# A change to a kernel

A Trainium2 kernel in raw Bass. Each change is traced through the code before it is run; then its result is given, and at the end why.

## The inputs

From the reference program:

~~~python
D_MODEL = 1024
BATCH = 1
SEQ = 512
DEPTH = 2
MLA_HEADS = 8
MLA_NOPE = 64
MLA_ROPE = 32
MLA_V = 64
Q_LORA = 384
KV_LORA = 256
MLA_WIDTH = MLA_HEADS * MLA_V
DIL_PAIRS = ((128, 1), (512, 4), (2048, 16))
DIL_GROUPS = 3
DIL_HEADS = 8
DIL_HD = 64
DIL_WIDTH = DIL_HEADS * DIL_HD
ROT_DIM = DIL_HD // 4
MIX_WIDTH = MLA_WIDTH + DIL_WIDTH
ROPE_THETA = 500000.0
Q_BLOCK = 128
EPS = 1e-6
IN_SPLITS = (Q_LORA, KV_LORA, MLA_ROPE, MLA_WIDTH, 3 * DIL_GROUPS * DIL_WIDTH, DIL_WIDTH)
IN_WIDTH = Q_LORA + KV_LORA + MLA_ROPE + MLA_WIDTH + 3 * DIL_GROUPS * DIL_WIDTH + DIL_WIDTH
GRID_W = 64
CTX_LEN = 256
N_Q_HEADS = 8
N_KV_HEADS = 2
HEAD_DIM = 64
Q_PER_KV = N_Q_HEADS // N_KV_HEADS
ATTN_WIDTH = N_Q_HEADS * HEAD_DIM
KV_WIDTH = N_KV_HEADS * HEAD_DIM
ROPE_THETA_2 = 10000.0
POOL_WINDOWS = (2, 4, 8, 16)
POOL_GROUP = 128
POOL_WIDTH = POOL_GROUP * len(POOL_WINDOWS)
SG_GROUPS = 4
SG_GROUP_WIDTH = 128
SG_CHUNK = 128
SG_WIDTH = SG_GROUPS * SG_GROUP_WIDTH
CONV_K = 3
def setup_inputs(seed=0):
    out = dict(first_inputs(seed))
    for name, value in second_inputs(seed + 1).items():
        if name != "x":
            out[name + "_2"] = value
    return out
def setup_inputs(seed=0):
    import zlib
    import numpy as np
    out = dict(_drawn_inputs(seed))
    spreads = {}
    factors = {'norm_g': 8.0,
     'q_norm_g': 8.0,
     'kv_norm_g': 8.0,
     'ctx_2': 5.451,
     'q_gain_2': 8.0,
     'k_gain_2': 8.0,
     'sg_gain_2': 4.651,
     'router_g_b_2': 20.897,
     'router_e_b_2': 22.484,
     'sg_b_2': 3.356}
    for name, (base, spread) in spreads.items():
        noise = np.random.default_rng([zlib.crc32(name.encode()), seed]).standard_normal(out[name].shape)
        drawn = base * np.exp(spread * noise) if base else spread * noise
        out[name] = __import__('jax').numpy.asarray(drawn.astype(out[name].dtype))
    for name, factor in factors.items():
        out[name] = (out[name] * factor).astype(out[name].dtype)
    return out
~~~

## The kernel

This version passes the check below. Parts that the changes do not touch are left out, as marked.

~~~python
import concourse.bass as bass
import numpy as np
from concourse import mybir
from contextlib import ExitStack
F32 = mybir.dt.float32
BF16 = mybir.dt.bfloat16
I32 = mybir.dt.int32
ALU = mybir.AluOpType
ACT = mybir.ActivationFunctionType
AX = mybir.AxisListType
ds = bass.ds
P = 128
S, D = 512, 1024
NT, KD = S // P, D // P
# ... lines 15 to 27 left out
WRAP = 16
# ... lines 29 to 42 left out
PIECES = 5
PIECE_COL = (0, 3 * D, MODW, MODW + 3 * D, 2 * MODW)
GATE_COL = (2 * D, 5 * D, MODW + 2 * D, MODW + 5 * D)
X_AT, XN_AT, W_AT, ARENA_AT = 0, 4096, 8192, 32768
POOL_WORDS = 46176
def first_block(nc, d, keep, stack, sems):
# ... lines 49 to 51 left out
    def sb(name, shape, dt=F32):
        return stack.enter_context(nc.sbuf_tensor(name, shape, dt))
    def sem(name):
        return sems.enter_context(nc.semaphore(name))
# ... lines 56 to 116 left out
    parts = at(W_AT + 7168, PIECES * 64)
# ... lines 118 to 191 left out
    QK_SLOT = (((1, 0, 1, 2), (2, 0, 2, 2), (1, 0, 1, 3)), ((2, 0, 2, 3), (1, 0, 1, 4), (2, 0, 2, 4)),
# ... lines 193 to 199 left out
    if True:
        @on("sync")
        def _(sp):
# ... lines 203 to 206 left out
            def queries_keys(L, hp, g):
                slot, at, loaded, _ = QK_SLOT[hp][g]
# ... lines 209 to 225 left out
            for L in range(DEPTH):
                base = PA * L
                if L:
                    sp.wait_ge(pa_ready, base - PA + PA_GB + 4)
                    load(0, d["w_cq"][L], KD * 384)
                gate_cols(d["w_ga"][L, 0])
                if L:
                    sp.wait_ge(pa_ready, base - 1)
                load(1, d["w_ckv"][L], KD * 288)
                sp.dma_start(ukv_v[0], d["w_ukv"][L, 0]).then_inc(spare_loaded, 16)
                if L:
                    sp.wait_ge(pa_ready, base)
# ... lines 238 to 248 left out
                sp.wait_ge(pa_ready, base + PA_CKV)
                load(0, d["w_uq"][L], 3 * 1024)
                rows_out(0)
                sp.wait_ge(pa_ready, base + PA_V0)
                queries_keys(L, 0, 0)
                rows_out(1)
                sp.wait_ge(pa_ready, base + PA_VM)
# ... lines 256 to 258 left out
                sp.wait_ge(pa_ready, base + pa_qk(0, 0, 1) + 1)
                queries_keys(L, 0, 2)
                rows_out(3)
                sp.wait_ge(pa_ready, base + PA_MLA[1])
# ... lines 263 to 267 left out
                sp.wait_ge(pa_ready, base + pa_qk(0, 1, 1) + 1)
                queries_keys(L, 1, 0)
                sp.wait_ge(pa_ready, base + PA_MLA[2])
                gate_cols(d["w_ga"][L, 2])
                sp.wait_ge(pa_ready, base + PA_MLA[2] + 4)
                load(0, d["w_v"][L, 1], KD * 256)
                sp.wait_ge(pa_ready, base + pa_qk(0, 2, 1) + 1)
                queries_keys(L, 1, 1)
                sp.wait_ge(pa_ready, base + PA_MLA[3])
                gate_cols(d["w_ga"][L, 3])
                sp.wait_ge(pa_ready, base + pa_qk(1, 0, 1) + 1)
                queries_keys(L, 1, 2)
                sp.wait_ge(pa_ready, base + PA_MLA[3] + 3)
                gate_cols(d["w_gb"][L, 2])
                for hp in (1, 2):
                    sp.wait_ge(pa_ready, base + pa_qk(hp, 1 if hp == 1 else 0, 1) + 1)
                    queries_keys(L, hp + 1, 0)
                    if hp == 2:
                        sp.wait_ge(pa_ready, base + PA_NEAR_V[1][3] + 1)
                        sp.dma_start(ring[2][:, 2048:4096].rearrange("p (j n) -> p j n", j=2),
                                     d["w_gb"][L, 0:2].rearrange("j p n -> p j n")).then_inc(spare_loaded, 16)
                    sp.wait_ge(pa_ready, base + pa_qk(hp, 1, 1) + 1)
                    queries_keys(L, hp + 1, 1)
                    sp.wait_ge(pa_ready, base + pa_qk(hp, 2, 1) + 1)
                    queries_keys(L, hp + 1, 2)
                    sp.wait_ge(pa_ready, base + pa_v(hp, 3) + 1)
# ... lines 294 to 298 left out
                sp.wait_ge(pa_ready, base + pa_qk(3, 1, 1) + 1)
                load(OUT_SLOT[0], d["w_out"][L, 0], KD * 512)
                sp.wait_ge(pa_ready, base + pa_v(3, 3) + 1)
                load(0, d["w_gb"][L, 3], KD * P)
                sp.wait_ge(pa_ready, base + PA_GB + 2)
# ... lines 304 to 327 left out
        def _(pool):
            mod_v = d["mod_w"].rearrange("l (k p) n -> l p k n", p=P)
            def first(ap):
# ... lines 331 to 343 left out
            def pair(layer, col, out, row, n):
# ... lines 345 to 347 left out
                for b in range(2):
                    multiply(b, row, 16 * n + 16)
                    pool.dma_start(d["macc"][:, ds(out + b * MCH, MCH)], macc[:, b]).then_inc(m_stored, 16)
# ... lines 351 to 360 left out
            pool.dma_start(ys, qtab[:].rearrange("p (o h) n -> p o (h n)", o=1).to_broadcast(list(ys.shape))).then_inc(ys_filled, 16)
            pool.wait_ge(ys_filled, 16)
        @on("tensor")
        def _(pe):
# ... lines 365 to 491 left out
            def all_copied(L, events):
                for parity in range(2):
                    last = [n for n in events if (PA * L + n) % 2 == parity]
                    if last:
                        pe.wait_ge(*copied_of(PA * L + max(last)))
# ... lines 497 to 664 left out
        def _(act):
# ... lines 666 to 808 left out
        def _(dve):
# ... lines 810 to 815 left out
            def roped(part, cos, sin, half):
                sizes = [n for _, n in part.ap][1:]
# ... lines 818 to 836 left out
            def hT_half(L, t):
# ... lines 838 to 840 left out
                nc.vector.tensor_tensor(hT[:, 4:KD, tile(t)], psT[:, 1, :].rearrange("p (k n) -> p k n", k=4),
                                        gain.to_broadcast([P, 4, P]), ALU.mult).then_inc(turned_copied[1], 1)
# ... lines 843 to 1055 left out
            for i, (scale, gain) in enumerate(((8, C_N1), (104, C_N1), (32, C_N2), (56, C_N1 + KD), (80, C_N2 + KD))):
# ... lines 1057 to 1071 left out
POOL_W = (2, 4, 8, 16)
PAD = POOL_W[-1] // 2
EXPERTS, EG, D_EXP = 16, 4, 256
# ... lines 1075 to 1104 stand in the diff
    gB = gB_flat[:, 0:8 * S].rearrange("p (a n) -> p a n", a=8)
    psA, psT, psSO = (keep[n] for n in ("psA", "psT", "psSO"))
    psS, psO = psSO[:, 0:2, :], psSO[:, 2:4, :]
    def sb(name, shape, dt=F32):
        return stack.enter_context(nc.sbuf_tensor(name, shape, dt))
    def sem(name):
        return sems.enter_context(nc.semaphore(name))
# ... lines 1112 to 1115 left out
    wreg = pool_mem[:, W_AT:W_AT + 16384]
# ... lines 1117 to 1139 left out
    qT2 = wreg[:, 12288:14336].rearrange("p (j n) -> p j n", j=4)
    kT2, zeros2 = wreg[:, 14336:14336 + KEYS_2], wreg[:, 15360:15360 + KEYS_2]
# ... lines 1142 to 1153 left out
    ysb = wreg[:, 4096:6144].rearrange("p (b n) -> p b n", b=2)
    sg, hid, hidT = (wreg[:, a:a + 2 * D_EXP].rearrange("p (b n) -> p b n", b=2) for a in (2048, 2560, 3072))
    comb_rows = wreg[:, 3584:4096].rearrange("p (t n) -> p t n", t=NT)
    xg = wreg[:, 0:2048].rearrange("p (b n) -> p b n", b=2)
# ... lines 1158 to 1165 stand in the diff
    tab_at = 2048
    second_w = flat_mix[:, tab_at:tab_at + (NT - 1) * P].rearrange("p (t n) -> p t n", t=NT - 1)
    tab_free = [tab_at]
    def table(*shape):
        n = 1
        for x in shape:
            n *= x
        tab_free[0] += n
        v = flat_mix[:, tab_free[0] - n:tab_free[0]]
# ... lines 1175 to 1187 stand in the diff
    first2, where = table(NT, EG), table(TOP * NT)
    assert tab_free[0] <= 4096
    w_q, w_kv, w_p = (wreg[:, a:a + KD * n].rearrange("p (k n) -> p k n", k=KD) for a, n in ((0, 512), (4096, 256), (8192, 512)))
    def wslot(at, n=512, k=KD):
        return wreg[:, at:at + k * n].rearrange("p (k n) -> p k n", k=k)
# ... lines 1193 to 1200 left out
    rtb = sb("rtb", [P, DEPTH, EG + EXPERTS])
# ... lines 1202 to 1210 left out
    lg = sb("lg", [P, NT, EG + EXPERTS])
    gmax = sb("gmax", [P, NT])
    gexp = sb("gexp", [P, NT, EG])
    gsum = sb("gsum", [P, NT])
    ghot = sb("ghot", [P, NT, EG])
    ehot = sb("ehot", [P, 2, NT, EG])
    esel = sb("esel", [P, NT, EG])
    eexp = sb("eexp", [P, NT, EG])
    left = sb("left", [P, NT])
    prod = sb("prod", [P, NT, EG, EG])
    wts = sb("wts", [P, TOP, NT])
    rbias = prod[:, :, :, :].rearrange("p t a b -> p (t a b)")[:, 0:DEPTH * 20]
    N2_SHIFT = (24, 72)
    idx = sb("idx", [P, EXPERTS + OVER], I32)
    idx1 = sb("idx1", [P, 4], I32)
    slots = sb("slots", [P, TOP * NT], I32)
    plan = sb("plan", [P, EXPERTS + OVER + 1], I32)
    waited = keep["waited"]
    xf_ready, gates_loaded, mb_loaded, mod_ready, gates_biased, gb_ready, gb_copied, wi_loaded, cx_loaded, c_rms = (
        keep[n] for n in ("xf_ready", "gates_loaded", "mb_loaded", "mod_ready", "gates_biased", "gb_ready", "gb_copied", "wi_loaded",
# ... lines 1231 to 1266 left out
    plan_ready = sem("plan_ready")
# ... lines 1268 to 1275 left out
    idx_moved = sem("idx_moved")
    xg_loaded = [sem(f"xg_loaded{b}") for b in range(2)]
# ... lines 1278 to 1310 left out
    keep.update(w_q=w_q, w_kv=w_kv, w_p=w_p, cx=cx, mbrow=mbrow)
# ... lines 1312 to 1340 left out
    def modulated_low(act, first, t, mul, shift):
        act.wait_ge(t_ready, first + 2 * t + 1)
# ... lines 1343 to 1349 left out
    def modulated_high(dve, first, t, mul, shift, lows):
        dve.wait_ge(t_ready, first + 2 * t + 2)
# ... lines 1352 to 1367 left out
    keep.update(turn_tile=turn_rows_of, square_tile=square_tile, square_context=square_context, modulated_low=modulated_low,
                modulated_high=modulated_high, norm_residual=norm_residual)
    if True:
        @on("sync")
        def _(sp):
# ... lines 1373 to 1388 left out
            def expert_of(u):
                r = USES[u]
                return slice(r, r + 1) if r < STATIC else ds(ranked_expert(sp, r), 1)
            def load_gate_up(l, u, e):
                b = u % EXP_BUFS
                if u >= EXP_BUFS:
                    sp.wait_ge(gu_ready, (RUNS + 1) * l + RUN_OF[USES[u - EXP_BUFS]] + 1)
                sp.dma_start(gu_w[b], rows(d["w_gu"][l][e])).then_inc(exp_loaded[b], 16)
            def load_down(l, u, e):
                b = u % EXP_BUFS
                if u >= EXP_BUFS:
                    sp.wait_ge(yc_half[1], RUNS * l + RUN_OF[USES[u - EXP_BUFS]] + 1)
                sp.dma_start(down_w[b], rows(d["w_dn"][l][e])).then_inc(exp_loaded[b], 16)
            def load_experts(l, norm):
# ... lines 1403 to 1405 left out
                sp.dma_start(flat_mix[:, tab_at:tab_at + TABW], d["moe_tab"]).then_inc(mt_loaded, 16)
                for t in range(NT):
# ... lines 1408 to 1417 stand in the diff
                if l == 0:
                    sp.wait_ge(yc_half[1], SLOT3_RUN + 1)
                    load_odd(0)
                sp.wait_ge(plan_ready, 2 * l + 2)
                n = overflow(sp)
                sp.wait_ge(yc_half[1], RUNS * l + RUNS)
                with sp.Fori(0, 1) as z:
                    with sp.If(z < n):
                        with sp.Fori(0, OVER) as m:
                            with sp.If(m < n):
                                e = sp.value_load(plan[0:1, ds(m + EXPERTS, 1)], min_val=0, max_val=EXPERTS - 1)
                                sp.wait_ge(ov_stored[l], 16 * m + 16)
                                sp.sem_inc(waited, 1)
                                sp.dma_start(gu_w[0], rows(d["w_gu"][l][ds(e, 1)])).then_inc(ov_w[l], 16)
                                sp.dma_start(down_w[0], rows(d["w_dn"][l][ds(e, 1)])).then_inc(ov_w[l], 16)
# ... lines 1433 to 1475 left out
        def _(pool):
# ... lines 1477 to 1485 left out
            for g, w in enumerate(POOL_W):
# ... lines 1487 to 1497 left out
                nc.gpsimd.tensor_tensor(pbuf[:, g, PAD:PAD + S], sums[:, b, 0:S], pbuf[:, g, PAD:PAD + S],
                                        ALU.subtract).then_inc(pooled, 1)
            def experts(l):
# ... lines 1501 to 1513 stand in the diff
                        pool.indirect_dma_start(xg[lo:hi, b, :], None, d["xs"], bass.IndirectOffsetOnAxis(where_from, 0))\
                            .then_inc(xg_loaded[b], 16)
# ... lines 1516 to 1519 left out
                pool.wait_ge(plan_ready, 2 * l + 1)
# ... lines 1521 to 1523 left out
                pool.wait_ge(plan_ready, 2 * l + 2)
# ... lines 1525 to 1527 left out
                with pool.Fori(0, 1) as z:
                    with pool.If(z < n):
                        with pool.Fori(0, OVER) as m:
                            with pool.If(m < n):
                                pool.wait_ge(ov_index[l], 2)
                                nc.gpsimd.tensor_copy(idx1[:, 0:1], idx[:, ds(m + EXPERTS, 1)]).then_inc(ov_moved[l], 1)
# ... lines 1534 to 1550 left out
        def _(pe):
# ... lines 1552 to 1576 left out
            def out_product(l, halves):
                for w, wait in halves:
# ... lines 1579 to 1622 left out
            def experts(l):
# ... lines 1624 to 1637 left out
                for s in range(TOP * NT):
                    if s % NT == 0:
                        pe.wait_ge(pos_ready, TOP * l + s // NT + 1)
# ... lines 1641 to 1646 left out
                def turn_rows(c, first=False):
                    b = c % 2
                    pe.wait_ge(xg_loaded[b], GATHERED[b] * l + 16 * sum(len(PARTS[i]) for i in range(b, c + 1, 2)))
                    for half in range(2):
                        if not first:
# ... lines 1652 to 1655 left out
                def gate_up_first(ks):
# ... lines 1657 to 1660 left out
                        pe.wait_ge(xt_done[k // 4], (RUNS + 3) * l + k % 4 + 1)
                        m = nc.tensor.matmul(psA[:, 0, :], xgT[:, 0, k, :], gu_w[0][:, k, :],
                                             start=(k == 0), stop=(k == KD - 1))
# ... lines 1664 to 1670 stand in the diff
                    b = c % 2
                    for half in range(2):
# ... lines 1673 to 1679 stand in the diff
                def turn_hidden(c, b):
                    pe.wait_ge(hid_ready, RUNS * l + c + 1)
                    for k in range(2):
                        m = nc.tensor.transpose(psS[:, b, tile(k)], hid[:, b, tile(k)], ident[:])
                    m.then_inc(ht_ready, 1)
                def down(c):
                    b = c % 2
                    pe.wait_ge(ht_copied, RUNS * l + c + 1)
                    for half in range(2):
# ... lines 1689 to 1695 stand in the diff
                        m.then_inc(yc_half[half], 1)
                turn_rows(0, first=True)
# ... lines 1698 to 1700 left out
                def last_gate(c, ks):
                    b = c % 2
                    if ks[0] == 0:
                        for half in range(2):
# ... lines 1705 to 1711 stand in the diff
                        m.then_inc(gu_ready, 1)
# ... lines 1713 to 1719 stand in the diff
                for c in range(RUNS - 2):
                    turn_rows(c + 2)
# ... lines 1722 to 1731 left out
                pe.wait_ge(plan_ready, 2 * l + 2)
                n = overflow(pe)
                with pe.Fori(0, 1) as z:
                    with pe.If(z < n):
                        pe.wait_ge(ov_index[l], 1)
                        for s in range(TOP * NT):
# ... lines 1738 to 1947 left out
        def _(act):
# ... lines 1949 to 1957 left out
            def experts(l, mul, shift):
                def logits_out(t):
                    act.wait_ge(r_ready, R_TURNED[t] + 2 * NT * l)
                    nc.scalar.activation(logits_turned[:, t % 2, :], psS[:, t % 2, 0:P], ACT.Copy).then_inc(r_scalar, 1)
# ... lines 1962 to 1985 left out
                def output(c, b):
                    act.wait_ge(yc_copied, 2 * RUNS * l + 2 * c + 2)
                    act.dma_start(d["ys"][ROWS[c]:ROWS[c] + P, :], ysb[:, b, :]).then_inc(y_stored[b], 16)
# ... lines 1989 to 1998 left out
                act.wait_ge(plan_ready, 2 * l + 2)
                n = overflow(act)
                with act.Fori(0, 1) as z:
                    with act.If(z < n):
                        with act.Fori(0, OVER) as i:
                            with act.If(i < n):
# ... lines 2005 to 2015 left out
                                act.dma_start(d["ys"][ds(i * P + OVER_AT, P), :], ysb[:, 0, :]).then_inc(ov_stored[l], 16)
                act.wait_ge(comb_turned, l + 1)
                nc.scalar.activation(combT, psT[:, 0, :], ACT.Copy).then_inc(comb_copied, 1)
# ... lines 2019 to 2107 left out
        def _(dve):
            def modulated(first, out, width, mul, shift, ks):
                for k in ks:
                    dve.wait_ge(t_ready, first + k + 1)
                    nc.vector.tensor_scalar(out[:, k, :], psT[:, (first + k) % 2, 0:width], amul[:, mul, k:k + 1],
# ... lines 2113 to 2116 left out
            def col(x, n=EG):
                return x.rearrange("p (t o) -> p t o", o=1).to_broadcast([P, NT, n])
            def add_output(l, mul, shift, lows):
                if l == 0:
                    dve.wait_ge(o2_ready, PAIRS)
                    nc.vector.tensor_tensor(fold_logits, ident[:, 0:20], ident[:, 32:52], ALU.add)
                    for j in (2, 3):
                        dve.drain()
                        nc.vector.tensor_tensor(fold_logits, fold_logits, ident[:, 32 * j:32 * j + 20], ALU.add)
                    nc.vector.memset(rtw_flat[:, DEPTH * KD * 20:], 0.0)
                    dve.drain()
                    dve.sem_inc(r_vector, 1)
                for t in range(NT):
                    if t:
                        norm_residual(dve, N_MOE[l], t - 1)
                        modulated_high(dve, T_N2[l], t - 1, mul, None, lows)
# ... lines 2133 to 2158 left out
            def each(x, n):
                return x.rearrange("p (s o) -> p s o", o=1).to_broadcast([P, x.shape[-1], n])
            def along(x, m, n):
                return x.rearrange("p (o n) -> p o n", o=1).to_broadcast([P, m, n])
            def route(l):
# ... lines 2164 to 2169 left out
                nc.vector.tensor_tensor(gexp[:], lg[:, :, 0:EG], col(gmax[:]), ALU.subtract).then_inc(r_exp, 1)
# ... lines 2171 to 2184 left out
                nc.vector.tensor_tensor(eexp[:], esel[:], col(gmax[:]), ALU.subtract).then_inc(r_exp, 1)
# ... lines 2186 to 2201 left out
                for i in range(TOP):
                    nc.vector.tensor_tensor(sel[:, i, :].rearrange("p (t g e) -> p t g e", t=NT, g=EG),
                                            ehot[:, i].rearrange("p t (o e) -> p t o e", o=1).to_broadcast([P, NT, EG, EG]),
# ... lines 2205 to 2207 left out
                nc.vector.tensor_tensor(tok_hot, by_slot, each(tokid, EXPERTS), ALU.mult)
                dve.wait_ge(cnt_ready, l + 1)
                for i in range(TOP):
# ... lines 2211 to 2213 left out
                nc.vector.tensor_reduce(where, here, AX.X, ALU.add)
                dve.drain()
                for i in range(TOP):
                    own_slots = slice(NT * i, NT * i + NT)
                    nc.vector.scalar_tensor_tensor(slot_hot[:, own_slots, :], along(iota, NT, P), float(P), each(where[:, own_slots], P),
                                                   ALU.add, ALU.is_equal).then_inc(pos_ready, 1)
# ... lines 2220 to 2231 stand in the diff
                nc.vector.tensor_reduce(rank, square, AX.X, ALU.add)
                dve.drain()
                nc.vector.tensor_tensor(square, along(rank, EXPERTS, EXPERTS), each(eno, EXPERTS), ALU.is_equal)
                dve.drain()
                nc.vector.tensor_tensor(square, square, along(eno, EXPERTS, EXPERTS), ALU.mult)
                dve.drain()
                nc.vector.tensor_reduce(perm, square, AX.X, ALU.add)
                dve.drain()
                nc.vector.tensor_copy(plan[:, 0:EXPERTS], perm)
                dve.drain()
# ... lines 2242 to 2263 stand in the diff
                    nc.vector.tensor_reduce(incl, out, AX.X, ALU.add)
                    dve.drain()
                    out = big[:, 0:OVER * EXPERTS].rearrange("p (m e) -> p m e", m=OVER)
                    nc.vector.tensor_tensor(out, each(mno, EXPERTS), along(incl, OVER, EXPERTS), ALU.is_ge)
                    nc.vector.tensor_tensor(excl, incl, nch, ALU.subtract)
                    nc.vector.tensor_copy(plan[:, EXPERTS + OVER:], incl[:, EXPERTS - 1:EXPERTS])
                    dve.drain()
                    nc.vector.tensor_reduce(oplan, out, AX.X, ALU.add)
                    nc.vector.scalar_tensor_tensor(ofs, excl, float(P), base, ALU.mult, ALU.subtract)
                    dve.drain()
                    nc.vector.tensor_scalar(plan[:, EXPERTS:EXPERTS + OVER], oplan, float(EXPERTS - 1), None, ALU.min)
# ... lines 2275 to 2285 stand in the diff
                        nc.vector.tensor_tensor(out[:, i * 64:(i + 1) * 64], sel[:, i, :], at_slot.rearrange("p t e -> p (t e)"), ALU.mult)
                    dve.drain()
                    nc.vector.tensor_reduce(slot, out.rearrange("p (s e) -> p s e", e=EXPERTS), AX.X, ALU.add)
                    dve.drain()
                    nc.vector.tensor_scalar(relm[:], slot, float(LAST_END), None, ALU.subtract)
                    dve.drain()
                    nc.vector.tensor_scalar(kept[:], relm[:], -float(P), None, ALU.is_lt)
                    dve.drain()
                    nc.vector.scalar_tensor_tensor(kept[:], relm[:], 0.0, kept[:], ALU.is_ge, ALU.add)
                    dve.drain()
                    nc.vector.tensor_tensor(slots[:], slot, kept[:], ALU.mult)
                def overflow_hot():
                    nc.vector.tensor_tensor(past, each(slot, OVER + 1), along(othr, TOP * NT, OVER + 1), ALU.is_ge)
                    dve.drain()
                    nc.vector.tensor_reduce(ge_sum, past, AX.X, ALU.add)
                    nc.vector.tensor_tensor(chunk_hot, past[:, :, 0:OVER], past[:, :, 1:], ALU.subtract)
                    nc.vector.tensor_scalar(slot2, slot, float(OVER_AT), None, ALU.subtract)
# ... lines 2303 to 2308 left out
                    nc.vector.tensor_tensor(slot_hot, along(iota, TOP * NT, P), each(slot2, P), ALU.is_equal).then_inc(ov_index[l], 1)
                    dve.wait_ge(ov_pe[l], 1)
                    nc.vector.tensor_copy(idx[:, EXPERTS:], psS[:, 1, 0:OVER]).then_inc(ov_index[l], 1)
# ... lines 2312 to 2325 left out
                def hidden_out(c, b):
                    dve.wait_ge(ht_ready, RUNS * l + c + 1)
                    nc.vector.tensor_copy(hidT[:, b, :], psS[:, b, 0:D_EXP]).then_inc(ht_copied, 1)
# ... lines 2329 to 2340 left out
                def weights():
                    dve.wait_ge(r_scalar, (NT + 2) * l + NT + 2)
                    nc.vector.tensor_reduce(gsum[:], gexp[:], AX.X, ALU.add)
                    for i in range(TOP):
                        nc.vector.tensor_tensor(ehot[:, i], ehot[:, i], eexp[:], ALU.mult)
                    dve.drain()
                    nc.vector.tensor_reduce(wts[:], ehot[:], AX.X, ALU.add)
                    dve.drain()
                    nc.vector.tensor_tensor(left[:], wts[:, 0, :], wts[:, 1, :], ALU.add)
# ... lines 2350 to 2354 left out
                    nc.vector.tensor_tensor(wts[:], wts[:], left[:].rearrange("p (o t) -> p o t", o=1).to_broadcast([P, TOP, NT]),
                                            ALU.mult)
# ... lines 2357 to 2369 stand in the diff
                        nc.vector.tensor_scalar(second_w[:, t - 1, :], ident[:], wts[:, 1, t:t + 1], None, ALU.mult)
                    dve.drain()
# ... lines 2372 to 2375 left out
                times_up(0, 0)
                for c in range(RUNS - 2):
# ... lines 2378 to 2385 stand in the diff
                    output(c, c % 2)
                hidden_out(RUNS - 2, RUNS % 2)
# ... lines 2388 to 2392 left out
                with dve.Fori(0, 1) as z:
                    with dve.If(z < n):
                        overflow_hot()
                        with dve.Fori(0, OVER) as i:
                            with dve.If(i < n):
# ... lines 2398 to 2402 left out
                                nc.vector.tensor_copy(hidT[:, 0, :], psS[:, 0, 0:D_EXP]).then_inc(ov_dve[l], 1)
# ... lines 2404 to 2455 left out
            def sum_squares(i, cols, n, at):
                dve.wait_ge(sq_ready, i + 1)
                nc.vector.tensor_reduce(ssh[:, at:at + n], heads(sq[:, i % 2, cols], n), AX.X, ALU.add).then_inc(sq_used, 1)
            def roped(x, n, table, t):
                a, b = by_cos[:, 0:n * HD], by_sin[:, 0:n * HD]
                nc.vector.tensor_tensor(heads(a, n), heads(x, n), across(table[:, 0, t, :], n), ALU.mult)
                halves = "p (h b c n) -> p h b c n"
                sizes = dict(h=n, b=2, c=2)
# ... lines 2464 to 2586 left out
def layouts(inputs):
# ... lines 2588 to 2594 left out
    def tables(positions, dim, theta):
        c, s = rope(positions, dim, theta)
        both = np.stack([np.concatenate([c, c], -1), np.concatenate([-s, s], -1)])
# ... lines 2598 to 2601 left out
    wide = np.concatenate([flat, flat[0:WRAP]])[WRAP:].reshape(4, 4, 32).transpose(1, 0, 2).reshape(4, 128)
# ... lines 2603 to 2606 left out
    mask = np.where(valid, 0.0, 1e30).astype(np.float32).transpose(1, 0, 2)
    t = np.arange(512)
    counts = np.stack([np.minimum(t + w // 2, 512) - np.maximum(t - w // 2, 0) for w in (2, 4, 8, 16)])
    out = {
        "x": f["x"].reshape(128, 4, 1024).transpose(1, 0, 2),
        "prm1": np.concatenate([rows("norm_g", "q_norm_g", "kv_norm_g", "c_2", "c_ctx_2", "norm1_g_2", "norm2_g_2"),
                                      f["mod_b_2"][0].reshape(48, 128)]),
        "prm2": np.concatenate([f["mod_b_2"][1].reshape(48, 128), rows("sg_b_2", "pool_scale_2", "conv_w_2")]),
# ... lines 2615 to 2618 left out
        "mod_b_gates": f["mod_b_2"].reshape(2, 6, 1024)[:, [2, 5]].reshape(1, 4, 1024),
        "mod_w": f["mod_w_2"],
    }
    rows128 = np.arange(128)
    both = lambda a: np.broadcast_to(a, (128, a.shape[-1]))
    out["moe_tab"] = np.concatenate([
# ... lines 2625 to 2631 stand in the diff
    out["router_b"] = np.concatenate([f["router_g_b_2"], f["router_e_b_2"]], -1)
    for n in ("ctx", "even_w_in", "even_w_out", "odd_w_in", "odd_w_out", "pool_w", "sg_w"):
        out[n] = f[n + "_2"][0]
    paired = np.arange(512).reshape(2, 4, 64).transpose(1, 0, 2).reshape(-1)
    out["even_w_in"] = np.concatenate([out["even_w_in"][:, paired], out["even_w_in"][:, 512:]], 1)
    out["even_w_out"] = np.concatenate([out["even_w_out"][paired], out["even_w_out"][512:]], 0)
    for n in ("q_gain", "k_gain", "sg_gain"):
        out[n] = f[n + "_2"].reshape(-1)
    gate_up = np.concatenate([f["w_gate_2"], f["w_up_2"]], -1)
    out["w_gu"] = gate_up.reshape(2, 16, 8, 128, 512).transpose(0, 1, 3, 2, 4)
    out["w_dn"] = f["w_down_2"].reshape(2, 16, 2, 128, 1024).transpose(0, 1, 3, 2, 4)
    w_in = f["w_in"].reshape(DEPTH, KD, P, -1).transpose(0, 2, 1, 3)
    flat_rows = lambda a, lead: a.reshape(a.shape[:lead] + (P, -1))
    out["w_cq"] = flat_rows(w_in[..., 0:384], 1)
    out["w_ckv"] = flat_rows(w_in[..., 384:CQ_KV], 1)
    out["w_ga"] = flat_rows(w_in[..., GATE_A:DIL0].reshape(DEPTH, P, KD, 4, P).transpose(0, 3, 1, 2, 4), 2)
    dil = w_in[..., DIL0:GATE_B].reshape(DEPTH, P, KD, GROUPS, 3, 4, P)
# ... lines 2649 to 2673 left out
def program(nc, d, out):
# ... lines 2675 to 2679 left out
    with ExitStack() as both:
        def sb(name, shape):
            return both.enter_context(nc.sbuf_tensor(name, shape, F32))
# ... lines 2683 to 2697 left out
        for name in ("waited", "xf_ready", "gates_loaded", "mb_loaded", "folded", "mod_ready", "gates_biased", "gb_ready", "gb_copied", "cx_loaded",
                     "c_rms"):
            keep[name] = both.enter_context(nc.semaphore(name))
        keep["wi_loaded"] = [both.enter_context(nc.semaphore(f"wi_loaded{i}")) for i in range(3)]
        with ExitStack() as stack:
            start = first_block(nc, d, keep, stack, both)
        with ExitStack() as stack:
            rest = second_block(nc, d, keep, stack, both)
            with nc.Block() as block:
                @block.sync
                def _(sp):
# ... lines 2709 to 2711 left out
                def _(pool):
# ... lines 2713 to 2715 left out
                def _(pe):
# ... lines 2717 to 2719 left out
                def _(act):
# ... lines 2721 to 2723 left out
                def _(dve):
# ... lines 2725 to 2738 left out
~~~

## The check

Each version is built for the chip and then run in the instruction-level simulator with its race detector on. The run must end, and the outputs must be finite and agree with the reference within bounds. A version can fail by a data race, a semaphore race, a deadlock, NaN or inf, wrong values, a read of memory that it has not written, or a refusal by the build. The simulator fills memory that was never written with NaN and refuses most reads of bytes that still belong to an earlier tile. The race detector takes semaphore waits and drains, with what follows from them, as order. Queue order serves between TensorE's matmuls and transposes, except in the row-tile case below; on another engine it does not order a compute instruction's write after an earlier compute instruction's read, whatever the distance. It also counts as data races, when nothing orders them, two engines on one PSUM bank and 32-partition quadrant, reads included; two matmuls from different row tiles of one tiling mode into one bank and quadrant; and two Pool instructions in which different Q7 cores both read or both write the same 16 partitions, the cores being counted from each operand's start partition. A wait on an engine's compute instruction covers its earlier compute instructions. Most reads of SBUF or PSUM bytes last written under another tensor's name are refused, padding included.

## Change 1, to the kernel above

~~~diff
--- before.py
+++ after.py
@@ -1075,30 +1075,38 @@
 EXP_BUFS = 5
 EARLY = 3
 TOP = 2
-FULL, HALF = 10, 64
-PAIRED = EXPERTS - FULL
-STATIC = 4
-ORDER = "FFFFFPFFPFFPF"
-PARTS, ROWS = [], []
-for kind in ORDER:
-    done_f = sum(1 for p in PARTS if len(p) == 1)
-    done_p = len(PARTS) - done_f
-    if kind == "F":
-        PARTS.append(((done_f, 0, P),))
-        ROWS.append(P * done_f)
-    else:
-        PARTS.append(((FULL + 2 * done_p, 0, HALF), (FULL + 2 * done_p + 1, HALF, P)))
-        ROWS.append(P * FULL + P * done_p)
+STATIC = 3
+SIZES = (P,) * 5 + (96,) * 6 + (64,) * 5
+ORDER = "FFFXFXFXP"
+def plan_runs():
+    fulls, wide, split, halves = [list(r) for r in (range(5), range(5, 11), range(11, 14), range(14, 16))]
+    runs = []
+    for kind in ORDER:
+        if kind == "F":
+            runs.append(((fulls.pop(0), 0, 0, P),))
+        elif kind == "P":
+            runs.append(((halves.pop(0), 0, 0, 64), (halves.pop(0), 0, 64, P)))
+        else:
+            r = split.pop(0)
+            for first in (0, 32):
+                runs.append(((wide.pop(0), 0, 0, 96), (r, first, 96, P)))
+    return runs
+PARTS = plan_runs()
 RUNS = len(PARTS)
-USES = [r for parts in PARTS for r, _, _ in parts]
-RUN_OF = {r: c for c, parts in enumerate(PARTS) for r, _, _ in parts}
-MOVES = EXPERTS - STATIC
+ROWS = [P * c for c in range(RUNS)]
+USES = list(dict.fromkeys(r for parts in PARTS for r, _, _, _ in parts))
+RUN_OF = {r: c for c, parts in enumerate(PARTS) for r, _, _, _ in parts}
+BASES = {r: ROWS[c] + lo for c, parts in enumerate(PARTS) for r, first, lo, _ in parts if first == 0}
+JUMPS = {r: ROWS[c] + lo - first - BASES[r] for c, parts in enumerate(PARTS) for r, first, lo, _ in parts if first}
+STRIPS = [[(r, a, b) for r, _, lo, hi in parts for a, b in (((lo, lo + 64), (lo + 64, hi)) if hi - lo == 96 else ((lo, hi),))]
+          for parts in PARTS]
+MOVES = sum(1 for parts in PARTS for r, _, _, _ in parts if r >= STATIC)
 LOADED = [32 * len(USES[b::EXP_BUFS]) for b in range(EXP_BUFS)]
 GATHERED = [16 * sum(len(parts) for parts in PARTS[b::2]) for b in range(2)]
 STORED = [16 * len(range(b, RUNS - 1, 2)) for b in range(2)]
 OVER_AT = P * RUNS
 LAST_END = ROWS[-1] + P
-OVER = 9
+OVER = 10
 YS_ROWS = P * (RUNS + OVER)
 def second_block(nc, d, keep, stack, sems):
     ident, prmT, gB_flat, mT, ones, eps = (keep[n] for n in ("ident", "prmT", "gB_flat", "mT", "ones", "eps"))
@@ -1158,8 +1166,8 @@
     xgT = wreg[:, 6144:8192].rearrange("p (b k n) -> p b k n", b=2, k=KD)
     ylast = wreg[:, 7168:8192]
     slot_hot = wreg[:, 4096:5120].rearrange("p (s n) -> p s n", n=P)
-    big = wreg[:, 5120:6144]
     logits_turned, combT, fold_logits = part(12296, 2, P), part(12552, NT * P), part(13320, EG + EXPERTS)
+    big = combT
     relm, kept = sb("relm", [P, TOP * NT]), sb("kept", [P, TOP * NT])
     def ygat(i, t):
         return part(2 * D * t + D * i, D)
@@ -1175,13 +1183,14 @@
         return v.rearrange("p (a b) -> p a b", a=shape[0]) if len(shape) == 2 else v
     tri, low16, iota, tokid = table(P), table(EXPERTS, EXPERTS), table(P), table(TOP * NT)
     eno, first4, earlier, ranked, static = table(EXPERTS), table(EG), table(EG, EG), table(TOP, EG), table(EXPERTS)
+    prefer, sizes, bases, jumps = (table(EXPERTS) for _ in range(4))
     jthr, mno, othr = table(NT), table(OVER), table(OVER + 1)
     TABW = tab_free[0] - tab_at
     sel, cnt, selsum = table(TOP, NT * EXPERTS), table(NT + 1, EXPERTS), table(NT + 1, EXPERTS)
     nch, incl, excl, full, key, rank = (table(EXPERTS) for _ in range(6))
-    perm, cap, base, ofs = (table(EXPERTS) for _ in range(4))
+    perm, cap, base, jump, ofs = (table(EXPERTS) for _ in range(5))
     oplan, slot, slot2, ge_sum = table(OVER), table(TOP * NT), table(TOP * NT), table(TOP * NT)
-    at_slot, prio_hot = table(NT, EXPERTS), table(NT, EG)
+    at_slot, in_slot, prio_hot = table(NT, EXPERTS), table(NT, EXPERTS), table(NT, EG)
     past, chunk_hot = table(TOP * NT, OVER + 1), table(TOP * NT, OVER)
     tok_hot, here = table(TOP * NT, EXPERTS), table(TOP * NT, EXPERTS)
     ahead, beats, beaten = table(NT, EG * EG), table(NT, EG), table(NT, EG)
@@ -1408,10 +1417,9 @@
                     store_rows(t)
                 sp.wait_ge(r_ready, R_LOGITS[3] + 2 * NT * l)
                 sp.wait_ge(xs_stored, 16 * NT * (l + 1))
-                sp.wait_ge(xg_loaded[0], GATHERED[0] * l + 32)
+                sp.wait_ge(plan_ready, 2 * l + 1)
+                sp.wait_ge(xg_loaded[1], GATHERED[1] * l + 16)
                 for u in range(EARLY, EXPERTS):
-                    if USES[u] == STATIC:
-                        sp.wait_ge(plan_ready, 2 * l + 1)
                     e = expert_of(u)
                     load_gate_up(l, u, e)
                     load_down(l, u, e)
@@ -1501,13 +1509,14 @@
                 moved = [0]
                 def gather(c):
                     b = c % 2
-                    for i, (r, lo, hi) in enumerate(PARTS[c]):
+                    for i, (r, first, lo, hi) in enumerate(PARTS[c]):
+                        taken = slice(first, first + hi - lo)
                         if r < STATIC:
-                            where_from = idx[0:hi - lo, r:r + 1]
+                            where_from = idx[taken, r:r + 1]
                         else:
                             j = 2 * b + i
                             e = ranked_expert(pool, r)
-                            nc.gpsimd.tensor_copy(idx1[:, j:j + 1], idx[:, ds(e, 1)]).then_inc(idx_moved, 1)
+                            nc.gpsimd.tensor_copy(idx1[0:hi - lo, j:j + 1], idx[taken, ds(e, 1)]).then_inc(idx_moved, 1)
                             moved[0] += 1
                             pool.wait_ge(idx_moved, MOVES * l + moved[0])
                             where_from = idx1[0:hi - lo, j:j + 1]
@@ -1664,7 +1673,7 @@
                     if ks[-1] == KD - 1:
                         m.then_inc(gu_ready, 1)
                 def weights(c):
-                    for r, _, _ in PARTS[c]:
+                    for r, _, _, _ in PARTS[c]:
                         u = USES.index(r)
                         pe.wait_ge(exp_loaded[u % EXP_BUFS], LOADED[u % EXP_BUFS] * l + 32 * (u // EXP_BUFS + 1))
                 def gate_up(c):
@@ -1673,7 +1682,7 @@
                         pe.wait_ge(xt_done[half], (RUNS + 3) * l + c + 4)
                     weights(c)
                     for k in range(KD):
-                        for r, lo, hi in PARTS[c]:
+                        for r, lo, hi in STRIPS[c]:
                             m = nc.tensor.matmul(psA[lo:hi, b, :], xgT[:, b, k, lo:hi], gu_w[USES.index(r) % EXP_BUFS][:, k, :],
                                                  start=(k == 0), stop=(k == KD - 1))
                     m.then_inc(gu_ready, 1)
@@ -1689,7 +1698,7 @@
                         if c:
                             pe.wait_ge(yc_copied, 2 * RUNS * l + 2 * c + half - 1)
                         for k in range(2):
-                            for r, lo, hi in PARTS[c]:
+                            for r, lo, hi in STRIPS[c]:
                                 m = nc.tensor.matmul(psO[lo:hi, half, :], hidT[:, b, k * P + lo:k * P + hi],
                                                      down_w[USES.index(r) % EXP_BUFS][:, k, half * 512:half * 512 + 512],
                                                      start=(k == 0), stop=(k == 1))
@@ -1705,7 +1714,7 @@
                             pe.wait_ge(xt_done[half], (RUNS + 3) * l + c + 4)
                         weights(c)
                     for k in ks:
-                        for r, lo, hi in PARTS[c]:
+                        for r, lo, hi in STRIPS[c]:
                             m = nc.tensor.matmul(psA[lo:hi, b, 0:D_EXP], xgT[:, b, k, lo:hi], gu_w[USES.index(r) % EXP_BUFS][:, k, 0:D_EXP],
                                                  start=(k == 0), stop=(k == KD - 1))
                     if ks[-1] == KD - 1:
@@ -1713,7 +1722,7 @@
                 def last_up(c):
                     b = c % 2
                     for k in range(KD):
-                        for r, lo, hi in PARTS[c]:
+                        for r, lo, hi in STRIPS[c]:
                             m = nc.tensor.matmul(psT[lo:hi, b, 0:D_EXP], xgT[:, b, k, lo:hi], gu_w[USES.index(r) % EXP_BUFS][:, k, D_EXP:],
                                                  start=(k == 0), stop=(k == KD - 1))
                     m.then_inc(gu_ready, 1)
@@ -2220,12 +2229,12 @@
                 nc.vector.tensor_copy(cnt.rearrange("p t e -> p (t e)"), psO[:, 1, 0:(NT + 1) * EXPERTS])
                 dve.drain()
                 last = cnt[:, NT, :]
-                nc.vector.scalar_tensor_tensor(full, last, float(HALF), static, ALU.is_gt, ALU.max)
-                dve.drain()
-                nc.vector.scalar_tensor_tensor(key, full, -float(EXPERTS), eno, ALU.mult, ALU.add)
+                nc.vector.scalar_tensor_tensor(full, last, float(EXPERTS), prefer, ALU.mult, ALU.add)
+                dve.drain()
+                nc.vector.tensor_tensor(key, full, static, ALU.max)
                 dve.drain()
                 square = big[:, 0:EXPERTS * EXPERTS].rearrange("p (e j) -> p e j", e=EXPERTS)
-                nc.vector.tensor_tensor(square, along(key, EXPERTS, EXPERTS), each(key, EXPERTS), ALU.is_lt)
+                nc.vector.tensor_tensor(square, along(key, EXPERTS, EXPERTS), each(key, EXPERTS), ALU.is_gt)
                 dve.wait_ge(idx_ready, l + 1)
                 nc.vector.tensor_copy(idx[:, 0:EXPERTS], psS[:, 0, 0:EXPERTS]).then_inc(own_ready, 1)
                 dve.drain()
@@ -2242,22 +2251,24 @@
                 dve.sem_inc(plan_ready, 1)
             def experts(l, mul, shift):
                 route(l)
-                def places():
+                def planned():
                     last = cnt[:, NT, :]
-                    nc.vector.tensor_scalar(cap, rank, float(FULL), float(P), ALU.is_lt, ALU.mult)
-                    nc.vector.scalar_tensor_tensor(base, rank, float(FULL), rank, ALU.min, ALU.add)
-                    dve.drain()
-                    nc.vector.tensor_scalar(cap, cap, float(HALF), None, ALU.max)
-                    nc.vector.tensor_scalar(base, base, float(HALF), None, ALU.mult)
-                    dve.drain()
+                    square = big[:, 0:EXPERTS * EXPERTS].rearrange("p (e j) -> p e j", e=EXPERTS)
+                    for found, known in ((cap, sizes), (base, bases), (jump, jumps)):
+                        nc.vector.tensor_tensor(square, each(rank, EXPERTS), along(eno, EXPERTS, EXPERTS), ALU.is_equal)
+                        dve.drain()
+                        nc.vector.tensor_tensor(square, square, along(known, EXPERTS, EXPERTS), ALU.mult)
+                        dve.drain()
+                        nc.vector.tensor_reduce(found, square, AX.X, ALU.add)
+                        dve.drain()
                     nc.vector.tensor_tensor(excl, last, cap, ALU.subtract)
-                    nc.vector.tensor_tensor(at_slot, cnt[:, 0:NT, :], along(cap, NT, EXPERTS), ALU.is_ge)
                     dve.drain()
                     out = big[:, 0:EXPERTS * NT].rearrange("p (e j) -> p e j", e=EXPERTS)
                     nc.vector.tensor_tensor(out, each(excl, NT), along(jthr, EXPERTS, NT), ALU.is_gt)
                     dve.drain()
                     nc.vector.tensor_reduce(nch, out, AX.X, ALU.add)
                     dve.drain()
+                def overflow_planned():
                     out = big[:, 0:EXPERTS * EXPERTS].rearrange("p (e j) -> p e j", e=EXPERTS)
                     nc.vector.tensor_tensor(out, low16, along(nch, EXPERTS, EXPERTS), ALU.mult)
                     dve.drain()
@@ -2275,11 +2286,19 @@
                     nc.vector.scalar_tensor_tensor(ofs, ofs, float(OVER_AT), cap, ALU.add, ALU.subtract)
                     dve.drain()
                     dve.sem_inc(plan_ready, 1)
+                    nc.vector.tensor_tensor(ofs, ofs, jump, ALU.subtract)
+                    dve.drain()
+                def places():
+                    nc.vector.tensor_tensor(at_slot, cnt[:, 0:NT, :], along(cap, NT, EXPERTS), ALU.is_ge)
+                    nc.vector.tensor_scalar(in_slot, cnt[:, 0:NT, :], 32.0, None, ALU.is_ge)
+                    dve.drain()
                     nc.vector.tensor_tensor(at_slot, at_slot, along(ofs, NT, EXPERTS), ALU.mult)
+                    nc.vector.tensor_tensor(in_slot, in_slot, along(jump, NT, EXPERTS), ALU.mult)
                     dve.drain()
                     nc.vector.tensor_tensor(at_slot, at_slot, cnt[:, 0:NT, :], ALU.add)
-                    dve.drain()
-                    nc.vector.tensor_tensor(at_slot, at_slot, along(base, NT, EXPERTS), ALU.add)
+                    nc.vector.tensor_tensor(in_slot, in_slot, along(base, NT, EXPERTS), ALU.add)
+                    dve.drain()
+                    nc.vector.tensor_tensor(at_slot, at_slot, in_slot, ALU.add)
                     dve.drain()
                     out = big[:, 0:TOP * NT * EXPERTS]
                     for i in range(TOP):
@@ -2357,13 +2376,13 @@
                     dve.drain()
                 def last_weights():
                     flat_w = wts[:, :, :].rearrange("p i t -> p (i t)")
-                    hot = big.rearrange("p (s n) -> p s n", n=P)
-                    nc.vector.tensor_tensor(hot, iota.rearrange("p (o n) -> p o n", o=1).to_broadcast([P, TOP * NT, P]),
-                                            relm[:].rearrange("p (s o) -> p s o", o=1).to_broadcast([P, TOP * NT, P]), ALU.is_equal)
-                    dve.drain()
-                    nc.vector.tensor_tensor(hot, hot, flat_w.rearrange("p (s o) -> p s o", o=1).to_broadcast([P, TOP * NT, P]), ALU.mult)
-                    dve.drain()
-                    nc.vector.tensor_tensor(comb_rows, hot[:, 0:NT], hot[:, NT:], ALU.add)
+                    second = big.rearrange("p (s n) -> p s n", n=P)
+                    for i, hot in enumerate((comb_rows, second)):
+                        nc.vector.tensor_tensor(hot, along(iota, NT, P), each(relm[:, NT * i:NT * i + NT], P), ALU.is_equal)
+                        dve.drain()
+                        nc.vector.tensor_tensor(hot, hot, each(wts[:, i, :], P), ALU.mult)
+                    dve.drain()
+                    nc.vector.tensor_tensor(comb_rows, comb_rows, second, ALU.add)
                     nc.vector.tensor_tensor(flat_w, flat_w, kept[:], ALU.mult)
                     dve.drain()
                     for t in range(1, NT):
@@ -2378,8 +2397,11 @@
                     rows_out(c + 2, c % 2)
                     hidden_out(c, c % 2)
                     if c == 0:
+                        planned()
+                    elif c == 1:
+                        overflow_planned()
                         places()
-                    elif c == 1:
+                    elif c == 2:
                         weights()
                         last_weights()
                     times_up(c + 1, 1 - c % 2)
@@ -2625,7 +2647,9 @@
         rows128[:, None] < rows128[None, :],
         both(np.tri(16).reshape(1, 256)), both(rows128[None] - 128), np.tile(rows128[:, None] + 128 * np.arange(4)[None], (1, 2)),
         both(np.arange(16)[None]), both(np.arange(4, 0, -1)[None]), both(np.tri(4, 4, -1).reshape(1, 16)),
-        both((np.arange(2)[:, None] - 3 + np.arange(4)[None]).reshape(1, 8)), both((np.arange(16) < STATIC)[None]),
+        both((np.arange(2)[:, None] - 3 + np.arange(4)[None]).reshape(1, 8)), both(np.where(np.arange(16) < STATIC, 20000 - np.arange(16), 0)[None]),
+        both(15 - np.arange(16)[None]), both(np.array(SIZES)[None]), both(np.array([BASES[r] for r in range(16)])[None]),
+        both(np.array([JUMPS.get(r, 0) for r in range(16)])[None]),
         both(128 * np.arange(4)[None]), both(np.arange(OVER)[None]), both(OVER_AT + 128 * np.arange(OVER + 1)[None])],
         -1).astype(np.float32)
     out["router_w"] = np.concatenate([f["router_g_w_2"], f["router_e_w_2"]], -1)
~~~

### Trace

1. The hunks in order.
- Constants: `STATIC` 4→3, new `SIZES`, `ORDER`, four-field `PARTS`, `STRIPS`, `BASES`, `JUMPS`, `MOVES`, `OVER` 9→10.
- `big` moves from `wreg[:, 5120:6144]` onto `combT` (512 words).
- New tables `prefer, sizes, bases, jumps, jump, in_slot`.
- Sync: waits on `plan_ready` and `xg_loaded[1]` before the expert loads.
- Pool `gather`: partition slice `taken`, a copy into `idx1[0:hi - lo]`.
- PE: tuple unpacking; four matmul loops use `STRIPS` (`psA`, `psO`, `psT`).
- DVE `route`: the key is count-based, `is_gt`.
- DVE `places` split into `planned`, `overflow_planned`, `places`.
- `last_weights` works in two halves; calls shift to c = 0, 1, 2.
- Host table extended.

2. The plan by hand, as (rank, first, lo, hi).
- c0–c2: ranks 0, 1, 2, whole. c3: (5,0,0,96),(11,0,96,128). c4: (6,0,0,96),(11,32,96,128). c5: rank 3.
- c6: (7),(12,0). c7: (8),(12,32). c8: rank 4. c9: (9),(13,0). c10: (10),(13,32). c11: (14,0,0,64),(15,0,64,128).
- `RUNS` = 12. `USES` = 0,1,2,5,11,6,3,7,12,8,4,9,13,10,14,15.
- Parts number 19, so `MOVES` = 16; each non-static part increments `idx_moved` once. `GATHERED` = 16·9 and 16·10, the same form as the sum in `turn_rows`. The counts agree.

3. Can weight buffers deadlock? `load_gate_up(u)` needs the run of `USES[u-5]` finished; `RUN_OF` keeps the last run.
- u5 (needed c4) waits c0; u6 (c5) waits c1; u7 (c6) c2; u8 (c6) c3; u9 (c7) waits rank 11, c4.
- u10 (c8) c4; u11 (c9) c5; u12 (c9) c6; u13 (c10) rank 12, c7; u14 (c11) c7; u15 (c11) c8.
- The tightest distance is three runs. `weights(c)` needs both loads, and `down(c-3)` precedes `gate_up(c)`, as far as the printed loop shows. No cycle forms.

4. Sync waits. `USES[3]` = 5 is non-static, and `plan_ready` ≥ 2l+1 now precedes the whole loop. `xg_loaded[1]` ≥ 160l+16 is run 1's single gather. Can run 3's gathers fill that value? They overwrite `xg[:, 1]` and must follow PE's turn of run 1, which waits for the same full value; those Pool lines (1516–1527) are left out. Buffers 3 and 4 were guarded by run 2's gather and are now guarded by run 1's; their layout is left out. The point stays open.

5. Table space. Constants: 128+256+128+8+16+4+16+8+16+64+4+10+11 = 669. Work: 128+80+80+96+80+34+64+64+16+88+80+128+128+96+16+8 = 1186. 2048+1855 = 3903 ≤ 4096, plus any hidden lines. The host order `static, prefer, sizes, bases, jumps, jthr` matches the declarations. `second_w` covers the first 384 words (`tri`, `low16`); `low16` is read at c=1 and `second_w` written at c=2, with drains between. `iota` starts at 384 and survives.

6. Ranking. `full` = 16·count + 15 − e is unique, at most 8207; static keys 20000, 19999, 19998 are larger. `rank[e]` counts larger keys, so experts 0–2 take ranks 0–2. `cap`, `base`, `jump` are looked up by rank, each step drained.

7. Slots. Rank 11: `BASES` = 384+96 = 480, `JUMPS` = 512+96−32−480 = 96. Position 31 → 511; position 32 → 608 = row 96 of run 4; position 63 → 639. For overflow, at_slot = (ofs − jump) + cnt + jump + base, because cnt ≥ cap ≥ 64 > 32. Unsplit ranks have jump 0. `places` reads `ofs` after a drain. The arithmetic closes. The second `plan_ready` increment now comes at c=1; its waiters for 2l+2 follow their loops, except Pool's position, which is unseen.

8. `big = combT`. Uses take 256, 64, 160, 128 and 512 words, all within 512. ACT writes `combT` after `comb_turned`, which follows PE's use of `comb_rows`, written after the last read of `second`. In layer 1, DVE's `route` overwrites `combT` after layer 0's readers; the chain passes through the residual, in lines left out. In `last_weights`, i=1's first write goes to `second` with no conflict against i=0's multiply, and the drain covers both.

9. Matmul strips. Run 3: (0,64), (64,96), (96,128). Outputs start at partitions 0, 64, 96, which the Trainium skill (TensorE: Matmul & The Clock Gate) lists as legal column positions. Each strip sets `start` at k=0 on its own quadrants; the Trainium skill (PSUM — Partial Sum Buffer) says such a matmul clears bits only in the quadrants it writes. All use the full 128 rows, so no row-tile conflict arises.

10. The Pool copy. `tensor_copy(idx1[0:hi - lo, j:j + 1], idx[taken, ds(e, 1)])`.
- c3: i=0, j=2, partitions 0:96 → 0:96; i=1, j=3, 0:32 → 0:32.
- c4: i=0, j=0, `idx[0:96]`; i=1, j=1, `idx[32:64]` → `idx1[0:32]`.
- Counted from the operand's start partition, cores 0 and 1 read partitions 32–63 in the shifted copy, while cores 2 and 3 read them in the copy before it. The check counts this as a race unless ordered.
- Is it ordered? After each copy stands `pool.wait_ge(idx_moved, MOVES * l + moved[0])`, so every earlier copy is complete before the next instruction issues. The Trainium skill (GPSIMD Engine Reference) names a wait on the producer's completion semaphore as the ordering between Pool instructions. The same wait protects c5's full copy after the shifted one, and c7 and c10 likewise.
- Writes start at partition 0 throughout. The operands are SBUF int32 with a start of 32. On whether the builder accepts a shifted start together with a register offset, the Trainium skill does not say.
- `idx[:, 0:EXPERTS]` is written whole by DVE beforehand.

11. Rewrite of `idx1` column j against the gather of run c−2 that read it: the buffer-free wait lies in the omitted lines. `xg[96:128]` as a gather destination is a plain partition range; every run covers all 128 rows.

12. `OVER` = 10: capacity is 1536 against 1024 assignments, and the loops, `plan` and `idx` scale with the constant.

13. Weighing. No fault is certain from the printed lines. The riskiest new access is the shifted Pool read `idx[taken, ds(e, 1)]`, closed by `pool.wait_ge(idx_moved, ...)`. Remaining risks, by order met: a build refusal of that copy, a race from the earlier sync wait or the `combT` alias, wrong values. The version is expected to pass.

Verdict before the run: it passes the check (chance of passing: 62 in 100).

### Result

The version failed with a data race.

~~~text
RaceCondition: Serialization hazard (Pool instruction with Q7 core 2 reading SBUF partitions 32-47 then Pool instruction with Q7 core 0 reading SBUF partitions 32-47): the earlier instruction completes at semaphore $213 >= 48 and engine Pool has only waited for $213 >= 32 when the current instruction issues; two Q7 cores both reading, or both writing, the same 16 SBUF partitions at the same time can corrupt data and hang the Pool engine (seen on trn2 hardware). Make the Pool engine wait for the earlier instruction's completion before it issues the current one.
Earlier instruction:
I-1325 :  PL DMACopy out=[dt.float32@pool_mem_set+8192:[[46176, 96], [1, 1024]]] in=[dt.float32@xs_scratch_set:[[1024, 512], [1, 1024]], dt.int32@idx1_set:[[4, 96], [1, 1]], R[Pool_last_index_1323]] queue=qPoolDynamic mode=Copy oob_is_err=True cce_op=AluOpType.bypass single_packet=False ant_dge_precooked=False  update:S[xg_loaded0]+=16
Current instruction:
I-1335 :  PL TensorCopy out=[dt.int32@idx1_set+1:[[4, 32], [1, 1]]] in=[dt.int32@idx_set:R[Pool_tmp_1340][[26, 32], [1, 1]]]  update:S[idx_moved]++1
~~~

## Trying a fix

The earlier instruction, I-1325, is run 4's first gather: 96 indices from column 0 of `idx1`. Its increment takes `xg_loaded0` to 16 + 16 + 16 = 48 after runs 0 and 2, while Pool has waited for 32. The current I-1335 copies `idx[32:64]` for rank 11. Counted from that start, core 0 reads partitions 32-47, which core 2 may still read for the gather. Step 10 ordered only the copies: `idx_moved` says nothing of gathers. The change's `idx[taken, ds(e, 1)]` set this off. A shifted copy needs every earlier gather complete, on both semaphores, since run 3's 96-row gather on `xg_loaded[1]` is also unwaited. Runs 7 and 10 repeat the slip. A wait before the copy covers all three; shifting the gather's index operand instead could keep the core mismatch.

~~~diff
--- before.py
+++ after.py
@@ -1517,4 +1517,8 @@
                             j = 2 * b + i
                             e = ranked_expert(pool, r)
+                            if first:
+                                for a, issued in ((1 - b, 0), (b, i)):
+                                    issued += sum(len(PARTS[q]) for q in range(a, c, 2))
+                                    pool.wait_ge(xg_loaded[a], GATHERED[a] * l + 16 * issued)
                             nc.gpsimd.tensor_copy(idx1[0:hi - lo, j:j + 1], idx[taken, ds(e, 1)]).then_inc(idx_moved, 1)
                             moved[0] += 1
~~~

At run 4 the waits are 48 on each semaphore in layer 0: runs 1 and 3 give three parts, runs 0 and 2 plus the first wide part give three. Every counted gather is already issued and later ones follow the wait, so neither a deadlock nor a semaphore race should arise. The existing `idx_moved` wait orders the copy before later readers. The main risk is a fault the early stop hid, such as the earlier expert loads or the `combT` alias. Chance of passing: 69 in 100.

The patched version passed the check.

The pass confirms that waiting for the issued gathers closes the race; the patched version was not run on a chip. It cures the fault and gives up overlap between earlier gathers and the three shifted copies. Run 3's 32-row gather shares `xg_loaded[1]` with run 3's wide gather, and only the full count shows that the wide one has landed. That run 3's wide gather was "unwaited" rests on left-out lines. Making the shifted copy before its own run's wide gather would remove the named pair and its like in runs 7 and 10, but would not order the copy after the previous run's wide gather.

## Why change 1 failed

The rule comes from the check's description and the message: two unordered Pool instructions whose different cores read the same 16 partitions race, here even on different tensors. Before the change every index read printed in `gather` started at partition 0, so each core kept its own partitions and the gathers needed no order among those reads.

On trn2, two Q7 cores both reading or both writing the same 16 partitions at once have been seen to corrupt data and hang the engine, as the message says; whether they meet in this kernel depends on timing.

The trace in hindsight. Step 10 found the right instruction and the right rule, then paired it with the wrong neighbour. It closed with "so every earlier copy is complete before the next instruction issues". That is true, but it left the gathers out as Pool readers of partitions 32–63.

The printed loop issues `pool.indirect_dma_start(..., bass.IndirectOffsetOnAxis(where_from, 0))` between part 0's copy and part 1's copy. It increments `xg_loaded[b]`, and the wait on `idx_moved` stands before it.

The remark that the same wait protects c5, "and c7 and c10 likewise", holds for the copies after the shifted ones, but c7 and c10 also hold shifted copies of their own with the same gap. Step 11 looked at gathers as readers of `idx1` only for run c−2, not for the gather of the same run. Step 13 carried the false closure into the forecast. The counts in steps 2, 3, 5, 6 and 7 hold on recount.

To carry over. When a change gives a Pool operand a start partition other than 0, list every Pool instruction that may be in flight with it and also reads those partitions, or also writes them if the operand is written, indirect DMAs and their offset tensors included. For each pair whose cores differ, check that the Pool waits for the earlier one before it issues the later, by its own completion semaphore, by a wait from which its completion follows or by an explicit `pool.drain()`.
